# A change to a kernel

A Trainium2 kernel in Tile. Each change is traced through the code before it is run; then its result is given, and at the end why.

## The inputs

From the reference program:

~~~python
D_MODEL = 1024
BATCH = 1
SEQ = 1024
DEPTH = 2
CHUNK = 64
N_EVEN = (DEPTH + 1) // 2
N_ODD = DEPTH // 2
NORM_EPS = 1e-6
RW_WIDTH = D_MODEL // 2
RW_HEAD = 64
RW_HEADS = RW_WIDTH // RW_HEAD
RW_DECAY_LORA = 64
RW_AAA_LORA = 64
RW_GATE_LORA = 128
RW_COLS = 3 * RW_WIDTH + RW_DECAY_LORA + RW_AAA_LORA + RW_GATE_LORA
RW_LN_EPS = 64e-5
MB_WIDTH = D_MODEL // 2
MB_HEAD = 64
MB_HEADS = MB_WIDTH // MB_HEAD
MB_GROUPS = 2
MB_STATE = 128
MB_CONV = 4
MB_CONV_CH = MB_WIDTH + 2 * MB_GROUPS * MB_STATE
MB_COLS = MB_WIDTH + MB_CONV_CH + MB_HEADS
MB_NORM_EPS = 1e-5
EVEN_COLS = RW_COLS + MB_COLS
EVEN_OUT = RW_WIDTH + MB_WIDTH
ML_HEADS = 8
ML_V_WIDTH = D_MODEL
ML_QK_WIDTH = D_MODEL // 2
ML_DV = ML_V_WIDTH // ML_HEADS
ML_DQK = ML_QK_WIDTH // ML_HEADS
ML_GATE_CAP = 15.0
ODD_COLS = 2 * ML_QK_WIDTH + 2 * ML_V_WIDTH + 2 * ML_HEADS
N_MEM = 256
XA_HEADS = 4
XA_HEAD = D_MODEL // XA_HEADS
D_FF = 4 * D_MODEL
kernel_name = 'hybrid_rwkv7_mamba2_mlstm_trunk'
~~~

The reference program's inputs, by name, type and shape:

~~~text
x: float32 [1, 1024, 1024]
mem: float32 [1, 256, 1024]
norm_mix_pre: float32 [2, 1024]
norm_mix_post: float32 [2, 1024]
norm_xa_pre: float32 [2, 1024]
norm_xa_post: float32 [2, 1024]
norm_mem: float32 [2, 1024]
norm_ff_pre: float32 [2, 1024]
norm_ff_post: float32 [2, 1024]
xa_wq: float32 [2, 1024, 1024]
xa_wk: float32 [2, 1024, 1024]
xa_wv: float32 [2, 1024, 1024]
xa_wo: float32 [2, 1024, 1024]
ff_up: float32 [2, 1024, 4096]
ff_down: float32 [2, 4096, 1024]
ev_w_in: float32 [1, 1024, 3336]
ev_w_out: float32 [1, 1024, 1024]
rw_mu: float32 [1, 1792]
rw_w0: float32 [1, 512]
rw_w2: float32 [1, 64, 512]
rw_a0: float32 [1, 512]
rw_a2: float32 [1, 64, 512]
rw_g2: float32 [1, 128, 512]
rw_k_k: float32 [1, 512]
rw_k_a: float32 [1, 512]
rw_r_k: float32 [1, 8, 64]
rw_ln_w: float32 [1, 512]
rw_ln_b: float32 [1, 512]
mb_conv_w: float32 [1, 4, 1024]
mb_conv_b: float32 [1, 1024]
mb_dt_bias: float32 [1, 8]
mb_A_log: float32 [1, 8]
mb_D: float32 [1, 8]
mb_norm_w: float32 [1, 512]
ml_w_in: float32 [1, 1024, 3088]
ml_w_out: float32 [1, 1024, 1024]
ml_b_gates: float32 [1, 16]
ml_norm_w: float32 [1, 1024]
~~~

## The kernel

This version passes the check below. Parts that the changes do not touch are left out, as marked.

~~~python
import math
from contextlib import ExitStack
import numpy as np
import concourse.bass as bass
import concourse.tile as tile
from concourse import mybir
from concourse._compat import with_exitstack
F32 = mybir.dt.float32
F32R = mybir.dt.float32r
AF = mybir.ActivationFunctionType
ALU = mybir.AluOpType
P = 128
T = 1024
D = 1024
NT = T // P
NK = D // P
CH = 64
NCH = T // CH
NORM_EPS = 1e-6
RW_LN_EPS = 64e-5
# ... lines 21 to 28 stand in the diff
    c = np.zeros((P, C_N), np.float32)
    p = np.arange(P)
    s = p % CH
    t = np.arange(CH)
    c[:, C_ID:C_ID + P] = np.eye(P)
# ... lines 34 to 45 stand in the diff
class Trunk:
    def __init__(self, ctx, tc, A):
        self.ctx, self.tc, self.nc, self.A = ctx, tc, tc.nc, A
        nc = self.nc
        self.uid = 0
        self.pt = 0.0
        self.lag = 1.0
        self.wx, self.raw_n = None, 0
        q = "GSSSA"
        self.st0, self.st1, self.ld1, self.ld2, self.ldw = [{"S": nc.sync, "G": nc.gpsimd, "A": nc.scalar}[c].dma_start for c in q]
        self.streams = []
        self.cp = self.pool(ctx, "const")
        self.sm = self.pool(ctx, "small", 4)
        self.ed = self.pool(ctx, "edge", 2)
        self.wr = self.pool(ctx, "wr", 2)
        self.pd = ctx.enter_context(tc.tile_pool(name="pd", bufs=2, space=bass.MemoryType.PSUM))
        self.pm = ctx.enter_context(tc.tile_pool(name="pm", bufs=2, space=bass.MemoryType.PSUM))
        self.ps_n, self.ps_apart = 0, False
        self.dram = ctx.enter_context(tc.tile_pool(name="scratch", bufs=1, space=bass.MemoryType.DRAM))
        self.ct = self.cp.tile([P, C_N], F32, name="ct")
        nc.sync.dma_start(self.ct[:], A["consts"])
        self.pc = self.cp.tile([P, Q_N], F32, name="pc")
        nc.sync.dma_start(self.pc[:], A["pcols"])
        self.nh = self.cp.tile([P, 8], F32, name="nh")
        nc.gpsimd.memset(self.nh[:], -0.5)
        self.ident = self.ct[:, C_ID:C_ID + P]
        self.bones = self.ct[:, C_ONE:C_ONE + P]
    def n(self, s):
        self.uid += 1
        return f"{s}_{self.uid}"
    def pool(self, ctx, name, bufs=1, side=None):
        return ctx.enter_context(self.tc.tile_pool(name=self.n(name), bufs=bufs, reuse_waits="tile", side=side))
    def scratch(self, shape, dt=F32):
        nm = self.n("scr")
        return self.dram.tile(shape, dt, name=nm, tag=nm)
    def xtp(self, pool):
        return [pool.tile([P, NK, T], F32R, name=self.n(s), tag=s) for s in ("xth", "xtl")]
# ... lines 83 to 87 left out
    def psm(self, chain=False):
        self.ps_n += 1
        tag = "pk" if (chain if self.ps_apart else self.ps_n % 2) else "pm"
        return self.pm.tile([P, 512], F32, name=self.n("pm"), tag=tag)
    def bg(self, gen, lat=0.0, first=False, ahead=0):
        s = [self.pt + lat, gen, self.pt, ahead]
        if first:
            self.streams.insert(0, s)
        else:
            self.streams.append(s)
    def _ready(self, s):
        r = s[0]() if callable(s[0]) else s[0]
        return None if r is None else max(r, s[2])
    def _step(self, s):
        try:
# ... lines 103 to 107 left out
            s[0] = y if callable(y) else self.pt + y * self.lag
            s[2] = self.pt
        except StopIteration:
            self.streams.remove(s)
    def tick(self):
        again = True
        while again:
            again = False
            for s in self.streams:
                r = self._ready(s)
                if r is not None and r <= self.pt:
# ... lines 119 to 121 left out
    def until(self, cond):
        while not cond():
            best = None
            for s in self.streams:
                r = self._ready(s)
                if r is not None and (best is None or r < best[0]):
                    best = (r, s)
            assert best is not None, "streams wait for each other"
            self.pt = max(self.pt, best[0])
# ... lines 131 to 133 left out
    def mm(self, out, lhsT, rhs, start=True, stop=True):
        n = 1
        for _, c in rhs.ap[1:]:
            n *= c
        if lhsT.dtype == F32R:
            self.pt += max(0.1225, n / 2400 + 0.003)
        else:
            self.pt += max(0.1, 4 * n / 2400 + 0.02)
        self.nc.tensor.matmul(out, lhsT=lhsT, rhs=rhs, start=start, stop=stop)
    def tr(self, out, in_, ident=None):
        self.pt += 0.1225
        self.nc.tensor.transpose(out, in_, self.ident if ident is None else ident)
    def mm3(self, out, a, b, start, stop):
        self.mm(out, a[0], b[0], start, False)
        self.mm(out, a[0], b[1], False, False)
        self.mm(out, a[1], b[0], False, stop)
# ... lines 150 to 153 left out
    def weights(self, src, scale=None, zero=None, into=None, raw=None):
        nc = self.nc
        self.raw_n += 1
        pool = self.wx if self.wx is not None and self.raw_n % 3 == 0 else self.wr
        if raw is None:
            raw = pool.tile([P, 1024], F32, name=self.n("wr"), tag="wr")
        if zero is not None:
# ... lines 161 to 164 left out
        if into is None:
# ... lines 166 to 169 left out
        if scale is None:
            self.split(w[0], w[1], raw[:])
        else:
            nc.scalar.activation(w[0], raw[:], AF.Copy, scale=scale)
            nc.vector.scalar_tensor_tensor(w[1], raw[:], scale, w[0].bitcast(F32), ALU.mult, ALU.subtract)
        return w
    def wstream(self, specs, ahead=1):
        got = []
        def load(i):
            while len(got) <= min(i, len(specs) - 1):
                s = specs[len(got)]
                got.append(self.weights(**s) if isinstance(s, dict) else self.weights(s))
        def get(i):
            load(i + ahead)
# ... lines 184 to 193 left out
        ps = self.psd()
# ... lines 195 to 205 left out
    def rstd(self, ss, n, eps, cols=1):
        nc = self.nc
        r1 = self.sm.tile([P, cols], F32, name=self.n("r1"), tag=f"r1{cols}")
        nc.gpsimd.tensor_scalar(r1[:], ss, 1.0 / n, eps, ALU.mult, ALU.add)
        r2 = self.sm.tile([P, cols], F32, name=self.n("r2"), tag=f"r2{cols}")
        nc.gpsimd.tensor_tensor(r2[:], r1[:], self.nh[:, :cols], ALU.pow)
        return r2
    def rms(self, src, junk, n=1024):
        ss = self.sm.tile([P, 1], F32, name=self.n("ss"), tag="ss")
        self.nc.scalar.activation(junk, src, AF.Square, accum_out=ss[:])
        return self.rstd(ss[:], n, NORM_EPS)
    def gain(self, row):
        g = self.ed.tile([P, D], F32, name=self.n("gain"), tag="gain", bufs=2)
        self.nc.sync.dma_start(g[:], row_bcast(row, D))
        return g
    def transpose_split(self, x, hi, lo):
        for h in range(2):
            ps = self.psm()
            for j in range(4):
                self.tr(ps[:, 128 * j:128 * j + 128], x[:, 512 * h + 128 * j:512 * h + 128 * j + 128])
            v = ps[:].rearrange("p (k t) -> p k t", t=128)
            self.split(hi[:, 4 * h:4 * h + 4, :], lo[:, 4 * h:4 * h + 4, :], v)
    def prenorm(self, x, gain, xn=None):
        if xn is None:
            xn = self.ed.tile([P, D], F32, name=self.n("xn"), tag="xn")[:]
        r = self.rms(x[:], xn)
        self.nc.vector.scalar_tensor_tensor(xn, x[:], r[:], gain[:], ALU.mult, ALU.mult)
        return xn
    def postnorm(self, ps, xsrc, xdst, gain, y=None):
        nc = self.nc
        xo = self.ed.tile([P, D], F32, name=self.n("xo"), tag="xo")
        nc.sync.dma_start(xo[:], xsrc)
        if y is None:
            y = self.ed.tile([P, D], F32, name=self.n("y"), tag="xn")[:]
        r = self.rms(ps, y)
        nc.vector.scalar_tensor_tensor(y, ps, r[:], gain[:], ALU.mult, ALU.mult)
        nc.vector.tensor_tensor(xo[:], xo[:], y, ALU.add)
        self.st0(xdst, xo[:])
        return xo
    def load_norm(self, src, gain, tiles, cond, free, done):
        yield cond
        x = self.ed.tile([P, D], F32, name=self.n("x"), tag="xo")
        self.nc.sync.dma_start(x[:], src)
        xn = self.prenorm(x, gain)
# ... lines 250 to 252 left out
        self.transpose_split(xn, hi, lo)
        done[0] += 1
    def tail_norm(self, xo, gain, hi, lo, done, lat=5.0, xn=None):
        xn = self.prenorm(xo, gain, xn)
        yield lat
        self.transpose_split(xn, hi, lo)
        done[0] += 1
    def memside(self, l, KP, VP, p1, p2, wx, ahead):
        nc, A = self.nc, self.A
        both = l == 0
# ... lines 263 to 285 left out
        for mt in range(2):
            self.bg(turn_mem(mt))
        self.tick()
        specs = []
        for w in ("xa_wk", "xa_wv", "xa_wqT", "xa_wo") if both else ("xa_wk", "xa_wqT", "xa_wv", "xa_wo"):
            for k in range(NK):
                d = dict(src=A[w][l, 128 * k:128 * k + 128, :])
                if w in ("xa_wk", "xa_wv"):
                    d["scale"] = gm[:, k:k + 1]
                specs.append(d)
        ws = self.wstream(specs, ahead)
        self.until(lambda: done[0] == 2)
        def kv_of(i, w0):
# ... lines 299 to 307 left out
            for mt in range(2):
                kv = p2.tile([P, D], F32, name=self.n("kv"), tag="kv")
                sc = rs[mt][:, i:i + 1]
                if mt:
                    nc.scalar.activation(kv[:], ps[mt][:], AF.Copy, scale=sc)
# ... lines 313 to 315 left out
                self.bg(turn(kv, th[:, :, sl], tl[:, :, sl]), 3.0 + mt)
            ths.append((th, tl))
        def fold(i, w0):
            th, tl = ths[i]
            self.until(lambda: cnt[1] >= 2 * i + 2)
            for h in range(4):
                w = [ws(w0 + 2 * h), ws(w0 + 1 + 2 * h)]
                for mt in range(2):
# ... lines 324 to 342 left out
                    nc.scalar.copy(o[:], ps[:])
# ... lines 344 to 348 left out
        for n_, (f, i) in enumerate(steps):
            f(i, NK * n_)
        self.wx = None
    def mix_tile(self, ps, col, out):
        nc = self.nc
        nc.scalar.activation(out, ps[:], AF.Copy, scale=self.omu[:, col:col + 1])
        nc.vector.scalar_tensor_tensor(out[:, 1:], ps[:, :T - 1], self.pc[:, Q_MU + col:Q_MU + col + 1], out[:, 1:], ALU.mult, ALU.add)
    def newton(self, x, y, u, eng=None):
# ... lines 357 to 359 left out
        nc.vector.tensor_scalar(u, u, -0.5, 1.5, ALU.mult, ALU.add)
        nc.vector.tensor_tensor(y, y, u, ALU.mult)
    def rw_pair(self, p, km, rm, vm, lora, wa, rm64, pool, pt, S):
        nc, pc = self.nc, self.pc
        mul, add = ALU.mult, ALU.add
        col = lambda q: pc[:, q + p:q + p + 1]
        nt = lambda s: self.ed.tile([P, T], F32, name=self.n(s), tag=s)
# ... lines 367 to 369 left out
        sg, a, sq = nt("xo"), nt("gain"), nt("xn")
        for rows, dst, q in ((slice(0, 64), sg, Q_W0), (slice(64, 128), a, Q_A0)):
            for sl in H:
                ps = self.psm()
                self.mm(ps[:], wa[rows, 128 * p:128 * p + 128], lora[rows, sl])
                nc.scalar.activation(dst[:, sl], ps[:], AF.Sigmoid, bias=col(q))
        nc.scalar.activation(sq[:], km[:], AF.Square, scale=col(Q_KK))
        L = nt("xo")
        v3 = lambda x: x.rearrange("p (c t) -> p c t", t=CH)
        nc.vector.tensor_tensor_scan(L[:], rm64[:], sg[:], 0.0, mul, add)
        rkw = self.sm.tile([P, P], F32, name=self.n("rkw"), tag="rkw", bufs=1)
        nc.gpsimd.tensor_scalar(rkw[:], self.bones, col(Q_RK), None, mul)
        yield 2.0
        for sl in H:
            ps = self.psm()
            self.mm(ps[:], self.bones, sq[:, sl])
            nc.vector.tensor_scalar(sq[:, sl], ps[:], 1e-24, None, ALU.max)
        y = nt("xn")
        u = pt.tile([P, T], F32, name=self.n("u"), tag="tmp")
        nc.scalar.activation(y[:], sq[:], AF.Ln)
        nc.scalar.activation(y[:], y[:], AF.Exp, scale=-0.5)
        ar = pool.tile([P, 2, T], F32, name=self.n("ar"), tag="ar")
        eP = ar[:, 1, :]
        nc.scalar.activation(eP, L[:], AF.Exp, scale=-CDEC)
        eN = nt("gain")
        nc.scalar.activation(eN[:], L[:], AF.Exp, scale=CDEC)
        self.newton(sq[:], y[:], u[:])
        yield 4.0
        kn = nt("xo")
        nc.vector.scalar_tensor_tensor(kn[:], km[:], col(Q_KK), y[:], mul, mul)
        bt = nt("xn")
        nc.vector.tensor_tensor(bt[:], kn[:], a[:], mul)
        nc.vector.tensor_tensor(bt[:], bt[:], eN[:], mul)
        yield 3.5
        nc.vector.scalar_tensor_tensor(v3(ar[:, 0, :])[:, :, 1:], v3(kn[:])[:, :, 1:], -1.0, v3(eP)[:, :, 0:CH - 1], mul, mul)
        nc.gpsimd.tensor_scalar(v3(ar[:, 0, :])[:, :, 0], v3(kn[:])[:, :, 0], -1.0, None, mul)
        nc.gpsimd.tensor_copy(self.PC[:, p, :], v3(eP)[:, :, CH - 1])
        nc.gpsimd.tensor_tensor(eP, rm[:], eP, mul)
        k2 = nt("xn")
        nc.scalar.activation(k2[:], a[:], AF.Identity, scale=col(Q_KA), bias=self.oka[:, p:p + 1])
        nc.vector.tensor_tensor(k2[:], k2[:], km[:], mul)
        yield 3.5
        kt = nt("xo")
        nc.vector.tensor_tensor(kt[:], k2[:], eN[:], mul)
        nc.gpsimd.tensor_tensor(k2[:], k2[:], rm[:], mul)
        self.km_free[0] += 1
# ... lines 416 to 423 stand in the diff
                rows = slice(CH * j, CH * j + CH)
                for x in range(2):
                    self.ld1(s[rows, :, x ^ j, :], D4[p, rows, 2 * i + x, :].rearrange("p (c t) -> p c t", t=CH))
        yield 10.0
        bv = nt("xn")
        for sl in H:
            ps = self.psm()
            self.mm(ps[:], rkw[:], k2[:, sl])
            nc.vector.tensor_tensor(bv[:, sl], ps[:], vm[:, sl], mul)
        self.vm_free[0] += 1
        self.st1(S["BV"][:, :, p, :].rearrange("w p t -> p w t"), bv[:].rearrange("p (w t) -> p w t", t=P))
        muv = self.ct[:, C_MU:C_MU + P].unsqueeze(1).broadcast_to([P, 4, P])
        for g in range(4):
            cg = slice(4 * g, 4 * g + 4)
            yield 2.5
            pss = [self.psm() for _ in range(2)]
            for c in range(4):
                for j in range(2):
                    s = slice(CH * j, CH * j + CH)
                    cc = 4 * g + c
                    self.mm(pss[j][:, P * c:P * c + P], st[0][s, cc].rearrange("p a t -> p (a t)"), ar[s, :, CH * cc:CH * cc + CH])
            AB = pt.tile([P, 2, 4, P], F32, name=self.n("AB"), tag="tmp")
            for j in range(2):
                nc.vector.tensor_tensor(AB[:, j], pss[j][:].rearrange("p (c t) -> p c t", t=P), muv, mul)
                self.st1(S["ABK"][cg, :, p, j, :].rearrange("c p t -> p c t"), AB[:, j])
            for i, s in enumerate(st):
                ps = self.psm()
                for c in range(4):
                    self.tr(ps[:, P * c:P * c + P], s[:, 4 * g + c].rearrange("p a t -> p (a t)"))
                tm = pool.tile([P, 4, P], F32, name=self.n("tm"), tag=f"tm{i}")
                nc.scalar.copy(tm[:].rearrange("p c t -> p (c t)"), ps[:])
                self.st1(S["TM"][i, cg, :, p, :].rearrange("c p t -> p c t"), tm[:])
        self.rw_done[0] += 1
    def rw_inverse(self, q, pool, pt, S):
# ... lines 458 to 460 left out
        block = lambda s: self.ed.tile([P, B, B], F32, name=self.n(s), tag="xo") if q else pool.tile([P, B, B], F32, name=self.n(s), tag=s)
# ... lines 462 to 473 left out
        for i in range(1, B):
            if i < 8 and i % 4 == 1 or i >= 8:
                pr = pt.tile([P, B, B], F32, name=self.n("pr"), tag="tmp")
            pv = pr[:, :i, :i]
            nc.vector.tensor_tensor(pv, Ts[:, :i, :i].rearrange("p k j -> p j k"), As[:, :i, i].unsqueeze(1).broadcast_to([P, i, i]), ALU.mult)
            nc.vector.tensor_reduce(Ts[:, i, :i], pv, mybir.AxisListType.X, ALU.add)
# ... lines 480 to 482 left out
        for n_, x in enumerate((Ts, As)):
            for a in range(2):
                for j in range(2):
                    r0 = 64 * a + 32 * j
                    for b in range(2):
                        dst = S["T"][n_, :, CH * j + B * b:CH * j + B * b + B, 2 * q + a, B * b:B * b + B]
                        (nc.scalar if b else nc.sync).dma_start(dst, x[r0 + 16 * b:r0 + 16 * b + 16])
        self.inv_done[0] += 1
        self.inv_t = self.pt + 5.0
    def rw_chunk(self, c, S, pool, sgd, g2):
        nc, ct = self.nc, self.ct
        mul, add = ALU.mult, ALU.add
        w, x = divmod(c, 2)
        cs = slice(CH * x, CH * x + CH)
        NB = 2
# ... lines 498 to 509 stand in the diff
        self.ld2(BK[:].rearrange("p a j t -> p a (j t)"), S["TM"][0, c])
# ... lines 511 to 517 stand in the diff
        ps = self.psm()
        pv = q4(ps[:, :256])
        ps2 = self.psm()
        pv2 = q4(ps2[:, :256])
        for a, j, s, o in heads:
            self.mm(pv[s, a], AB[s, a, j, 0:CH], Tn[s, a])
# ... lines 524 to 530 stand in the diff
        ps = self.psm()
# ... lines 532 to 561 stand in the diff
            pv = q4(ps[:, :256])
            for a, j, s, o in heads:
                self.mm(pv[s, a], BK[:, a, j], UV[:, a, j])
            S1 = pool.tile([P, 4, CH], F32, name=self.n("S"), tag="S")
            pcb = self.PC[:, :, c].unsqueeze(2).broadcast_to([P, 4, CH])
            if S0 is None:
                nc.vector.tensor_tensor(S1[:], pv, pcb, mul)
            else:
                nc.vector.tensor_tensor(S1[:], pv, S0[:], add)
# ... lines 571 to 615 stand in the diff
        nc.vector.tensor_tensor(yc, yc, ps[:], mul)
        self.st1(S["Y"][w, 0], yc)
        self.rp_done[0] += 1
    def yts(self, w):
        if w not in self.yt:
            self.yt[w] = [self.yp.tile([P, NK, P], F32R, name=self.n(s), tag=s) for s in ("yth", "ytl")]
            self.yt_n[w] = 0
        return self.yt[w]
    def yt_part(self, w):
        self.yt_n[w] += 1
        self.yt_t[w] = self.pt + 1.5
    def mb_conv(self, i, ps, pool, S):
        nc, pc = self.nc, self.pc
        e = pool.tile([P, T], F32, name=self.n("ce"), tag="cv")
        col = lambda k: pc[:, Q_CW + 4 * i + k:Q_CW + 4 * i + k + 1]
        nc.scalar.activation(e[:], ps[:], AF.Identity, scale=col(3), bias=pc[:, Q_CB + i:Q_CB + i + 1])
        for d in (1, 2, 3):
            nc.vector.scalar_tensor_tensor(e[:, d:], ps[:, :T - d], col(3 - d), e[:, d:], ALU.mult, ALU.add)
        sg = pool.tile([P, T], F32, name=self.n("cs"), tag="cv")
        nc.scalar.activation(sg[:], e[:], AF.Sigmoid)
        nc.gpsimd.tensor_tensor(e[:], e[:], sg[:], ALU.mult)
        self.st1(S["XBC"][:, :, i, :].rearrange("w p t -> p w t"), e[:].rearrange("p (w t) -> p w t", t=P))
    def rm128(self, pool):
        r = pool.tile([8, T], F32, name=self.n("rm128"), tag="tmp")
# ... lines 640 to 642 left out
    def mb_dt(self, ps, pool, S):
        nc, pc = self.nc, self.pc
        nt = lambda s: pool.tile([8, T], F32, name=self.n(s), tag="cv")
        A8 = self.sm.tile([8, 1], F32, name=self.n("A8"), tag="A8")
        nc.scalar.activation(A8[:], pc[0:8, Q_S + 1:Q_S + 2], AF.Exp)
        nc.vector.tensor_scalar(A8[:], A8[:], -1.0, None, ALU.mult)
        x = nt("ce")
        nc.vector.tensor_scalar(x[:], ps[0:8, :], pc[0:8, Q_S:Q_S + 1], None, ALU.add)
        e = nt("cs")
        nc.vector.scalar_tensor_tensor(e[:], x[:], -1.0, x[:], ALU.mult, ALU.max)
        nc.scalar.activation(e[:], e[:], AF.Exp, scale=-1.0)
        nc.scalar.activation(e[:], e[:], AF.Ln, bias=1.0)
        nc.vector.scalar_tensor_tensor(x[:], x[:], 0.0, e[:], ALU.max, ALU.add)
        self.st1(S["AD"][1], x[:])
        nc.vector.tensor_scalar(e[:], x[:], A8[:], None, ALU.mult)
        r = self.rm128(pool)
        nc.vector.tensor_tensor_scan(x[:], r[:], e[:], 0.0, ALU.mult, ALU.add)
        self.st1(S["AD"][0], x[:])
    def mb_z(self, t, xt, ws, pool, S):
        nc = self.nc
        ts = slice(P * t, P * t + P)
        ps = self.psm()
# ... lines 665 to 671 left out
        self.st1(S["Z"][t], sg[:])
    def mb_window(self, w, S, Db, pool):
        nc, ct = self.nc, self.ct
        mul, add, sub = ALU.mult, ALU.add, ALU.subtract
        ws = slice(P * w, P * w + P)
        b64 = lambda x: x.unsqueeze(2).broadcast_to([P, 8, CH])
        h8 = lambda x: x.rearrange("p (h c) -> p h c", h=8)
        nt = lambda s: pool.tile([P, 512], F32, name=self.n(s), tag=s, bufs=1)
        yield lambda: 0.0 if self.mw_s[0] >= w else None
        xbc = pool.tile([P, 8, P], F32, name=self.n("xbc"), tag="xbc", bufs=1)
        self.ld2(xbc[:], S["XBC"][w])
        z = nt("z")
        self.ld2(z[:], S["Z"][w])
        aB = pool.tile([P, 8, P], F32, name=self.n("aB"), tag="aB", bufs=1)
        ad = S["AD"][0, :, ws]
        self.ld2(aB[:], bass.AP(ad.tensor, ad.offset, [[0, P], [T, 8], [1, P]]))
        a8 = pool.tile([8, 2, P], F32, name=self.n("a8"), tag="a8", bufs=1)
        self.ld2(a8[:], S["AD"][:, :, ws].rearrange("a h t -> h a t"))
        yield 4.5
        ps = self.psm()
        for i in range(2):
            self.tr(ps[:, 8 * i:8 * i + 8], a8[:, i, :], self.ident[0:8, 0:8])
        aT = self.sm.tile([P, 2, 8], F32, name=self.n("aT"), tag="aT")
        nc.vector.tensor_copy(aT[:].rearrange("p a h -> p (a h)"), ps[:, 0:16])
        ps = self.psm()
        for i in range(4):
            self.tr(ps[:, 128 * i:128 * i + 128], xbc[:, i, :])
        xdt, y = nt("xdt"), pool.tile([P, 512], F32, name=self.n("my"), tag="my")
        nc.vector.tensor_tensor(h8(xdt[:]), h8(ps[:]), b64(aT[:, 1, :]), mul)
        nc.vector.tensor_tensor(h8(y[:]), h8(ps[:]), b64(Db[:]), mul)
        ps = self.psm()
        for g in range(2):
            self.tr(ps[:, 128 * g:128 * g + 128], xbc[:, 4 + g, :])
        for g in range(2):
            self.mm(ps[:, 256 + 128 * g:384 + 128 * g], xbc[:, 4 + g, :], xbc[:, 6 + g, :])
        Bt = pool.tile([P, 2, P], F32, name=self.n("Bt"), tag="Bt", bufs=1)
        nc.scalar.copy(Bt[:].rearrange("p g n -> p (g n)"), ps[:, :256])
        CB = pool.tile([P, 2, P], F32, name=self.n("CB"), tag="CB", bufs=1)
        cau = ct[:, C_CAU:C_CAU + P]
        nc.vector.tensor_tensor(CB[:], ps[:, 256:].rearrange("p (g t) -> p g t", g=2), cau.unsqueeze(1).broadcast_to([P, 2, P]), mul)
        ea = self.sm.tile([P, 3, 8], F32, name=self.n("ea"), tag="ea")
        nc.scalar.activation(ea[:, 0, :], aT[:, 0, :], AF.Exp)
        nc.vector.tensor_tensor(ea[:, 1, :], aB[:, :, P - 1], aT[:, 0, :], sub)
        nc.scalar.activation(ea[:, 1, :], ea[:, 1, :], AF.Exp)
        nc.scalar.activation(ea[:, 2, :], aB[:, :, P - 1], AF.Exp)
# ... lines 717 to 719 left out
        nc.scalar.activation(G[:], G[:], AF.Exp)
        for g in range(2):
            gs = slice(4 * g, 4 * g + 4)
            nc.vector.tensor_tensor(G[:, gs, :], G[:, gs, :], CB[:, g, :].unsqueeze(1).broadcast_to([P, 4, P]), mul)
        xde = nt("xde")
        nc.gpsimd.tensor_tensor(h8(xde[:]), h8(xdt[:]), b64(ea[:, 1, :]), mul)
        yield 6.0
        M0 = self.M0
        if w < NT - 1:
            ps = self.psm()
            for g in range(2):
                c = slice(256 * g, 256 * g + 256)
                self.mm(ps[:, c], Bt[:, g, :], xde[:, c])
            M1 = pool.tile([P, 512], F32, name=self.n("M"), tag="M")
            if M0 is None:
                nc.vector.tensor_copy(M1[:], ps[:])
            else:
                nc.gpsimd.tensor_tensor(h8(M1[:]), h8(M0[:]), b64(ea[:, 2, :]), mul)
                nc.vector.tensor_tensor(M1[:], M1[:], ps[:], add)
            self.M0 = M1
        ps = self.psm()
        for h in range(8):
            c = slice(CH * h, CH * h + CH)
            self.mm(ps[:, c], G[:, h, :], xdt[:, c])
        nc.vector.tensor_tensor(y[:], y[:], ps[:], add)
        if M0 is not None:
            ps = self.psm()
            for g in range(2):
                c = slice(256 * g, 256 * g + 256)
                self.mm(ps[:, c], xbc[:, 6 + g, :], M0[:, c])
            t = nt("xde")
            nc.vector.tensor_tensor(h8(t[:]), h8(ps[:]), b64(ea[:, 0, :]), mul)
            nc.gpsimd.tensor_tensor(y[:], y[:], t[:], add)
        nc.gpsimd.tensor_tensor(y[:], y[:], z[:], mul)
        self.mw_s[0] += 1
        ss = self.sm.tile([P, 2], F32, name=self.n("ss2"), tag="ss2")
        jk = nt("xde")
        for g in range(2):
            c = slice(256 * g, 256 * g + 256)
            nc.scalar.activation(jk[:, c], y[:, c], AF.Square, accum_out=ss[:, g:g + 1])
        r = self.rstd(ss[:], 256, MB_EPS, 2)
# ... lines 761 to 764 left out
        ps = self.psm()
        for i in range(4):
            self.tr(ps[:, 128 * i:128 * i + 128], y[:, 128 * i:128 * i + 128])
        nc.scalar.copy(y[:], ps[:])
        self.st1(S["Y"][w, 1], y[:])
        self.mb_done[0] += 1
    def mix_join(self, w, S):
        yield lambda: 0.0 if self.op_done[0] >= w - 1 and self.mw_done[0] >= w and self.rp_done[0] > w and self.mb_done[0] > w else None
        y = self.wr.tile([P, NK, P], F32, name=self.n("yr"), tag="wr")
        nc = self.nc
        self.ld2(y[:].rearrange("p (a k) t -> p a (k t)", a=2), S["Y"][w].rearrange("a p t -> p a t"))
        yield 3.0
        yt = self.yts(w)
        self.split(yt[0][:], yt[1][:], y[:])
        self.yt_part(w)
        self.mw_done[0] += 1
    def outproj(self, w, wo, x_in, x_out, gain):
        ts = slice(P * w, P * w + P)
        yt = self.yt.pop(w)
        ps = self.psd()
        for h in range(2):
            sl = slice(512 * h, 512 * h + 512)
            for k in range(NK):
                self.mm3(ps[:, sl], (yt[0][:, k, :], yt[1][:, k, :]), (wo[k][0][:, sl], wo[k][1][:, sl]), k == 0, k == NK - 1)
        self.postnorm(ps[:], x_in[ts, :], x_out[ts, :], gain)
# ... lines 790 to 796 stand in the diff
        self.km_free, self.vm_free, self.mw_s = [0], [0], [0]
        self.S_c, self.S_t, self.inv_t = 0, 0.0, 0.0
        self.rw_done, self.inv_done, self.ck_done, self.mw_done, self.mb_done = [0], [0], [0], [0], [0]
        self.yt, self.yt_n, self.yt_t = {}, {}, {}
        self.rp_done, self.op_done = [0], [0]
        far = ExitStack()
        self.wb = self.pool(near, "wb", 2, sides[0])
        pt = self.pool(near, "tmp", 2, sides[0])
        pq = self.pool(far, "mq", 1, sides[1])
        self.omu = pq.tile([P, 14], F32, name="omu")
        nc.vector.tensor_scalar(self.omu[:], pc[:, Q_MU:Q_MU + 14], -1.0, 1.0, ALU.mult, ALU.add)
        self.oka = pq.tile([P, 4], F32, name="oka")
        nc.vector.tensor_scalar(self.oka[:], pc[:, Q_KA:Q_KA + 4], -1.0, 1.0, ALU.mult, ALU.add)
        self.PC = pq.tile([P, 4, NCH], F32, name="PC")
        sgd = pq.tile([P, T], F32, name="sgd")
        order = [12, 13]
# ... lines 813 to 821 left out
        lora = p1.tile([P, T], F32, name="lora")
# ... lines 823 to 827 left out
        rm64 = p1.tile([P, T], F32, name="rm64")
# ... lines 829 to 832 left out
        def zeros():
            for c in range(0, NCH, 4):
                for i in range(2):
                    nc.sync.dma_start(S["T"][i, c:c + 4].rearrange("c p a t -> p c (a t)"), zt[:].unsqueeze(1).broadcast_to([P, 4, 256]))
                    yield 12.0
        self.bg(zeros(), 20.0)
        self.mix_tile(pss[0], 12, lora)
        nc.scalar.activation(lora[0:64, :], lora[0:64, :], AF.Tanh)
        self.mix_tile(pss[1], 13, sgd)
        nc.scalar.activation(sgd[:], sgd[:], AF.Sigmoid)
        for q in range(2):
            self.bg(self.rw_inverse(q, p2, pt, S))
        m = []
        def chunks():
            yield lambda: 0.0 if self.rw_done[0] == 4 and self.inv_done[0] >= 1 else None
            c1.close()
            closed[0] = 1
            self.ps_apart = True
# ... lines 851 to 856 stand in the diff
            p = self.pool(far, "w3", 2, sides[1])
            self.yp = self.pool(far, "yt", 2, sides[1])
            Db = p.tile([P, 8], F32, name="Db", bufs=1)
            nc.sync.dma_start(Db[:], row_bcast(A["mb_D"][0], 8))
            for w in range(NT):
                self.bg(self.mb_window(w, S, Db, p))
            for w in range(NT):
                self.bg(self.mix_join(w, S))
        dense, closed = [0], [0]
        self.bg(chunks())
        ws.load(2)
        for n_, i in enumerate(order[2:]):
            w = ws(2 + n_)
            ws.load(3 + n_)
            ps = self.fm(w, xt)
            if i < 14:
                s = ("rm", "km", "vm")[i // 4]
                self.until(lambda: self.vm_free[0] >= i % 4 if s == "vm" else self.km_free[0] >= i % 4 - 1)
                t = p2.tile([P, T], F32, name=self.n(s), tag=s, bufs=1 if s == "vm" else 2)
                self.mix_tile(ps, i, t[:])
                m.append(t)
                if len(m) == 3:
                    self.bg(self.rw_pair(i % 4, m[0], m[1], m[2], lora, wa, rm64, p2, pt, S), first=True)
                    m = []
            else:
                self.mb_conv(i - 14, ps, pt, S)
        w = ws(nw)
        self.until(lambda: closed[0])
        with ExitStack() as ctx:
            pz = self.pool(ctx, "zw", 2, sides[1])
            zw = []
            for j in range(2):
                z = pz.tile([P, 2, 1024], F32R, name=self.n("zw"), tag="zw")
                zw.append(self.weights(A["ev_z"][2 + j], into=(z[:, 0, :], z[:, 1, :])))
            ps = self.fm(w, xt)
            zw = [ws(nw + 1), ws(nw + 2)] + zw
            self.mb_dt(ps, pt, S)
            for t in range(NT):
                self.mb_z(t, xt, zw, pt, S)
# ... lines 896 to 905 left out
        sc = [None if k < 4 else pc[:, Q_MBN + k - 4:Q_MBN + k - 3] for k in range(NK)]
# ... lines 907 to 910 left out
    def mix_end(self, l, near, far, sides, pw, src, scales, x_in, x_out):
        wo = self.w8(pw)
        n = [0]
        def load():
            for k in range(NK):
                self.weights(src[0, P * k:P * k + P, :], scale=scales[k], into=wo[k])
                n[0] += 1
                yield 1.2
        self.bg(load(), first=True)
# ... lines 920 to 922 left out
        for w in range(NT):
            self.until(lambda: self.yt_n.get(w) == 1)
            self.pt = max(self.pt, self.yt_t[w])
# ... lines 926 to 928 left out
    def ml_gates(self, ps, pool, S):
        nc, pc = self.nc, self.pc
        mul, add, sub = ALU.mult, ALU.add, ALU.subtract
        nt = lambda s, n=8: pool.tile([n, T], F32, name=self.n(s), tag=s, bufs=1)
        gs = nt("gs", 40)
        bg = self.sm.tile([40, 1], F32, name=self.n("bg"), tag="bg")
        nc.vector.tensor_scalar(bg[:], pc[0:40, Q_S + 2:Q_S + 3], 1.0 / GATE_CAP, None, mul)
        nc.scalar.activation(gs[:], ps[0:40, :], AF.Tanh, scale=1.0 / GATE_CAP, bias=bg[:])
        nc.vector.tensor_scalar(gs[:], gs[:], GATE_CAP, None, mul)
        e = nt("ge", 40)
        nc.vector.scalar_tensor_tensor(e[32:40], gs[32:40], -1.0, gs[32:40], mul, ALU.max)
        nc.scalar.activation(e[32:40], e[32:40], AF.Exp, scale=-1.0)
        nc.scalar.activation(e[32:40], e[32:40], AF.Ln, bias=1.0)
        nc.vector.scalar_tensor_tensor(e[32:40], gs[32:40], 0.0, e[32:40], ALU.min, sub)
        lf = nt("lf")
        nc.sync.dma_start(lf[:], e[32:40, :])
        li = gs[0:8, :]
        m = nt("gm")
        nc.vector.tensor_tensor_scan(m[:], lf[:], li, 0.0, add, ALU.max)
        rm = nt("rm")
# ... lines 949 to 951 left out
        b = nt("gb")
        nc.vector.tensor_tensor_scan(b[:], rm[:], lf[:], 0.0, mul, add)
        bm = nt("bm")
# ... lines 955 to 959 left out
        si = nt("rm")
        mp = self.sm.tile([8, 8], F32, name=self.n("mp"), tag="mp")
        nc.vector.memset(mp[:], 0.0)
        nc.vector.tensor_copy(mp[:, 1:8], w8(m[:])[:, 0:7, P - 1])
        nc.vector.tensor_tensor(w8(si[:]), w8(bm[:]), mp[:].unsqueeze(2).broadcast_to([8, 8, P]), add)
        nc.scalar.activation(si[:], si[:], AF.Exp)
        nc.sync.dma_start(S["G"][1], si[:])
        ws = nt("gb")
        nc.vector.tensor_tensor(w8(ws[:]), w8(lb[:]), w8(bm[:])[:, :, P - 1:P].broadcast_to([8, 8, P]), add)
        nc.scalar.activation(ws[:], ws[:], AF.Exp)
        nc.sync.dma_start(S["G"][3], ws[:])
        nc.scalar.activation(m[:], m[:], AF.Exp, scale=-1.0)
        nc.sync.dma_start(S["G"][4], m[:])
    def ml_window(self, w, S, pool):
        nc, ct = self.nc, self.ct
        mul, add = ALU.mult, ALU.add
# ... lines 976 to 984 left out
        nc.sync.dma_start(G[:], bass.AP(ap.tensor, ap.offset, [[0, P], [T, 8], [1, P]]))
        sib = pool.tile([P, 4, P], F32, name=self.n("sib"), tag="sib")
        for j in range(2):
            ap = S["G"][1, j:8, ws]
            nc.sync.dma_start(sib[CH * j:CH * j + CH], bass.AP(ap.tensor, ap.offset, [[0, CH], [2 * T, 4], [1, P]]))
# ... lines 990 to 993 left out
        ps = self.psm()
        for i in range(3):
            self.tr(ps[:, 8 * i:8 * i + 8], g3[:, i, :], self.ident[0:8, 0:8])
        gT = self.sm.tile([P, 3, 8], F32, name=self.n("gT"), tag="gT")
        nc.vector.tensor_copy(gT[:].rearrange("p a h -> p (a h)"), ps[:, 0:24])
        for h in range(8):
            nc.vector.tensor_scalar(G[:, h, :], G[:, h, :], gT[:, 0, h:h + 1], 1.0, add, ALU.min)
        nc.scalar.activation(G[:], G[:], AF.Exp)
        cau = ct[:, C_CAU:C_CAU + P].unsqueeze(1)
        nc.gpsimd.tensor_tensor(G[:], G[:], cau.broadcast_to([P, 8, P]), mul)
        qs = pool.tile([P, 4, P], F32, name=self.n("qs"), tag="qs", bufs=1)
        if w > 0:
            nc.vector.tensor_tensor(qs[:], qk[:, 0], sib[:], mul)
        hs = lambda h: slice(CH * (h % 2), CH * (h % 2) + CH)
        ps = self.psm()
        for a in range(4):
            self.tr(ps[:, P * a:P * a + P], qk[:, 1, a, :])
        kw = pool.tile([P, 8, CH], F32, name=self.n("kw"), tag="kw", bufs=1)
        if w < NT - 1:
            nc.vector.tensor_tensor(kw[:], ps[:].rearrange("p (h c) -> p h c", h=8), gT[:, 1, :].unsqueeze(2).broadcast_to([P, 8, CH]), mul)
        yield 5.5
        pss = [self.psm() for _ in range(2)]
        for h in range(8):
            i = h // 2
            self.mm(pss[h % 2][:, P * i:P * i + P], qk[hs(h), 1, i, :], qk[hs(h), 0, i, :])
        for g, ps in enumerate(pss):
# ... lines 1020 to 1023 left out
        if w < NT - 1:
            C1 = pool.tile([P, 4, P + 1], F32, name=self.n("C"), tag="C")
            for g0, gn in ((0, 2), (2, 2)):
                ps = self.psm()
                pv = ps[:, :gn * (P + 1)].rearrange("p (a v) -> p a v", v=P + 1)
                for i in range(gn):
                    for j in range(2):
                        h = 2 * (g0 + i) + j
                        self.mm(pv[hs(h), i, :], kw[:, h, :], v1[:, h, :])
                if C0 is None:
                    nc.vector.tensor_copy(C1[:, g0:g0 + gn, :], pv)
                else:
                    for i in range(gn):
                        a = g0 + i
                        nc.vector.scalar_tensor_tensor(C1[:, a, :], C0[:, a, :], sib[:, a, P - 1:P], pv[:, i, :], mul, add)
# ... lines 1039 to 1041 left out
        y = self.ed.tile([P, 8, P], F32, name=self.n("ly"), tag="xn")
        so = self.ed.tile([P, 8, P], F32, name=self.n("so"), tag="xo")
        nc.sync.dma_start(so[:].rearrange("p h v -> p (h v)"), S["O"][w])
        dn = self.sm.tile([P, 2, 8], F32, name=self.n("dn"), tag="dn")
        for g0, gn in ((0, 3), (1, 3), (6, 1), (7, 1)):
            ps = self.psm()
            pv = ps[:, :gn * (P + 1)].rearrange("p (h v) -> p h v", v=P + 1)
            for i in range(gn):
                h = g0 + 2 * i
                self.mm(pv[:, i, :], G[:, h, :], v1[:, h, :], True, C0 is None)
                if C0 is not None:
                    self.mm(pv[:, i, :], qs[hs(h), h // 2, :], C0[hs(h), h // 2, :], False, True)
            c = slice(g0, g0 + 2 * gn - 1, 2)
            nc.vector.tensor_scalar(dn[:, 0, c], pv[:, :, P], -1.0, None, mul)
            nc.vector.tensor_tensor(dn[:, 0, c], dn[:, 0, c], pv[:, :, P], ALU.max)
            nc.vector.tensor_tensor(dn[:, 0, c], dn[:, 0, c], gT[:, 2, c], ALU.max)
            nc.vector.reciprocal(dn[:, 1, c], dn[:, 0, c])
            nc.vector.tensor_tensor(y[:, c, :], pv[:, :, 0:P], dn[:, 1, c].unsqueeze(2).broadcast_to([P, gn, P]), mul)
        self.mw_y[0] += 1
        ss = self.sm.tile([P, 8], F32, name=self.n("ss8"), tag="ss8")
        for h in range(8):
            nc.scalar.activation(G[:, h, :], y[:, h, :], AF.Square, accum_out=ss[:, h:h + 1])
        r = self.rstd(ss[:], P, NORM_EPS, 8)
# ... lines 1065 to 1072 left out
    def mixer1(self, xt, near, sides, prev, x_in, x_out, cond, _):
        nc, A, pc = self.nc, self.A, self.pc
        S = {"QK": self.scratch([NT, P, 2, 4, P]), "V": self.scratch([NT, P, D]), "O": self.scratch([NT, P, D]), "G": self.scratch([5, 8, T])}
# ... lines 1076 to 1078 left out
        self.rp_done, self.op_done = [0], [0]
# ... lines 1080 to 1140 left out
    def xattn(self, l, near, sides, pw, xa, x_in, x_out, KP, VP):
# ... lines 1142 to 1149 left out
        def pt(t):
# ... lines 1151 to 1170 left out
        for t in range(NT):
# ... lines 1172 to 1180 left out
            sm = self.sm.tile([P, 4], F32, name=self.n("sm"), tag="sm")
            pr.append(self.wr.tile([P, 1024], F32, name=self.n("p"), tag="wr") if t < 2 else p1.tile([P, 1024], F32, name=self.n("p"), tag=f"p{t}"))
# ... lines 1183 to 1187 left out
            pv = pr[t][:].rearrange("p (h m) -> p h m", m=256)
# ... lines 1189 to 1214 left out
    def mlp(self, l, xt, qx, side, x_in, x_out, cond, l_next=None):
# ... lines 1216 to 1248 left out
        def add(ps, t, h, c):
# ... lines 1250 to 1281 left out
        for ps, (t, h) in zip(pss, th):
# ... lines 1283 to 1373 left out
~~~

## The check

Each version is built for the chip and then run in the instruction-level simulator with its race detector on. The run must end, and the outputs must be finite and agree with the reference within bounds. A version can fail by a data race, a semaphore race, a deadlock, NaN or inf, wrong values, a read of memory that it has not written, or a refusal by the build. The simulator fills memory that was never written with NaN and refuses most reads of bytes that still belong to an earlier tile. Tile gives a tile its slot at its first write; tiles of one tag take their slots in the order in which the code first writes them, while other ready work may be reordered; a deadlock over slots is found when the kernel is built.

## Change 1, to the kernel above

~~~diff
--- before.py
+++ after.py
@@ -21,8 +21,8 @@
 MB_EPS = 1e-5
 GATE_CAP = 15.0
 CDEC = math.exp(-0.5)
-C_ID, C_ONE, C_MU, C_M1, C_LEV, C_CAU, C_I64 = 0, 128, 256, 384, 448, 768, 896
-C_N = 960
+C_ID, C_ONE, C_MU, C_CAU, C_LEV = 0, 128, 256, 384, 512
+C_N = 576
 Q_MU, Q_W0, Q_A0, Q_KK, Q_KA, Q_RK, Q_LW, Q_LB, Q_CW, Q_CB, Q_MBN, Q_MLN, Q_S = 0, 14, 18, 22, 26, 30, 34, 38, 42, 74, 82, 86, 94
 Q_N = 97
 def const_table():
@@ -34,12 +34,8 @@
     c[:, C_ONE:C_ONE + P] = (p[:, None] // CH) == (p[None, :] // CH)
     c[:, C_MU:C_MU + CH] = s[:, None] < t[None, :]
     c[:, C_MU + CH:C_MU + 2 * CH] = s[:, None] <= t[None, :]
-    c[:, C_M1:C_M1 + CH] = (s[:, None] // 2 == t[None, :] // 2) & (s[:, None] < t[None, :])
-    for i, m in enumerate((2, 4, 8, 16, 32)):
-        r = (s[:, None] // (2 * m) == t[None, :] // (2 * m)) & ((s[:, None] // m) % 2 == 1) & ((t[None, :] // m) % 2 == 0)
-        c[:, C_LEV + CH * i:C_LEV + CH * (i + 1)] = r
+    c[:, C_LEV:C_LEV + CH] = ((s[:, None] // 32) % 2 == 1) & ((t[None, :] // 32) % 2 == 0)
     c[:, C_CAU:C_CAU + P] = p[:, None] <= p[None, :]
-    c[:, C_I64:C_I64 + CH] = s[:, None] == t[None, :]
     return c
 def row_bcast(ap, n, parts=P):
     return bass.AP(ap.tensor, ap.offset, [[0, parts], [1, n]])
@@ -416,8 +412,8 @@
         D4 = S["FM"]
         for i, x in enumerate((bt, kt, ar[:, 0, :], vm)):
             self.st1(D4[p, :, i, :], x[:] if i != 2 else x)
-        for x in range(2):
-            self.st1(S["AR"][:, :, p, x].rearrange("w p t -> p w t"), ar[:, x].rearrange("p (w t) -> p w t", t=P))
+        self.st1(S["AR0"][:, :, p].rearrange("c p t -> p c t"), v3(ar[:, 0]))
+        self.st1(S["AR1"][:, :, p].rearrange("w p t -> p w t"), ar[:, 1].rearrange("p (w t) -> p w t", t=P))
         st = [pool.tile([P, NCH, 2, CH], F32, name=self.n(s), tag=s) for s in ("bk", "av")]
         for i, s in enumerate(st):
             for j in range(2):
@@ -498,12 +494,16 @@
         q4 = lambda v: v.rearrange("p (a t) -> p a t", a=4)
         nt = lambda s, b=None: pool.tile([P, 4, CH], F32, name=self.n(s), tag=s, bufs=b)
         heads = [(a, j, slice(CH * j, CH * j + CH), slice(CH - CH * j, 2 * CH - CH * j)) for a in range(4) for j in range(2)]
-        yield lambda: 0.0 if self.ck_done[0] >= c + 1 - NB and self.rp_done[0] >= w - 2 else None
+        yield lambda: 0.0 if self.ck_done[0] >= c + 1 - NB and self.rp_done[0] >= w - 1 else None
         if x == 0:
-            self.ar = pool.tile([P, 4, 2, P], F32, name=self.n("car"), tag="car")
-            self.ld2(self.ar[:], S["AR"][w])
-            self.yw = pool.tile([P, 4, P], F32, name=self.n("yw"), tag="yw", bufs=3)
-        ar, yw = self.ar, self.yw
+            self.ar1 = pool.tile([P, 4, P], F32, name=self.n("car"), tag="car")
+            self.ld2(self.ar1[:], S["AR1"][w])
+            self.yw = pool.tile([P, 8, CH], F32, name=self.n("yw"), tag="yw")
+        ar1, yw = self.ar1, self.yw
+        ar0, TB = self.diag[c % 2]
+        hs = (slice(0, CH), slice(CH, P))
+        for j in range(2):
+            self.ld2(ar0[hs[j], :, j, :], S["AR0"][c, hs[j]])
         AB = pool.tile([P, 4, 2, P], F32, name=self.n("cAB"), tag="cAB")
         self.ld2(AB[:], S["ABK"][c])
         BK = pool.tile([P, 4, 2, CH], F32, name=self.n("cBK"), tag="cBK")
@@ -511,7 +511,7 @@
         UV = pool.tile([P, 4, 2, CH], F32, name=self.n("cUV"), tag="cUV")
         self.ld2(UV[:].rearrange("p a j t -> p a (j t)"), S["TM"][1, c])
         yield lambda: self.inv_t if self.inv_done[0] == 2 else None
-        Tn, TT = nt("cT"), nt("cTT")
+        Tn, TT = nt("cT", 1), nt("cTT")
         self.ld2(Tn[:], S["T"][0, c])
         self.ld2(TT[:], S["T"][1, c])
         yield 4.5
@@ -524,7 +524,7 @@
         for a, j, s, o in heads:
             self.mm(pv2[s, a], AB[o, a, j, 0:CH], UV[o, a, j])
         X = nt("cR")
-        nc.vector.tensor_tensor(X[:], pv, ct[:, C_LEV + 4 * CH:C_LEV + 5 * CH].unsqueeze(1).broadcast_to([P, 4, CH]), mul)
+        nc.vector.tensor_tensor(X[:], pv, ct[:, C_LEV:C_LEV + CH].unsqueeze(1).broadcast_to([P, 4, CH]), mul)
         akv = nt("akv")
         nc.scalar.copy(akv[:], pv2)
         yield 1.0
@@ -532,30 +532,26 @@
         pv = q4(ps[:, :256])
         for a, j, s, o in heads:
             self.mm(pv[s, a], X[s, a], TT[s, a])
-        nc.vector.tensor_tensor(TT[:], pv, TT[:], add)
+        for j in range(2):
+            nc.vector.tensor_tensor(TB[hs[j], :, j, :], pv[hs[j]], TT[hs[j]], add)
         yield lambda: self.S_t if self.S_c == c else None
         S0 = self.S0
         R = akv
+        bd = lambda t, a: t[:, a].rearrange("p j t -> p (j t)")
         if S0 is not None:
             ps = self.psm(True)
             pv = q4(ps[:, :256])
-            for a, j, s, o in heads:
-                self.mm(pv[s, a], ar[s, a, 0, cs], S0[s, a])
+            for a in range(4):
+                self.mm(pv[:, a], bd(ar0, a), S0[:, a])
             R = nt("cR")
             nc.vector.tensor_tensor(R[:], pv, akv[:], add)
             yield 0.8
         ps = self.psm(True)
         pv = q4(ps[:, :256])
-        for a, j, s, o in heads:
-            self.mm(pv[s, a], TT[s, a], R[s, a])
+        for a in range(4):
+            self.mm(pv[:, a], bd(TB, a), R[:, a])
         nc.scalar.copy(UV[0:CH, :, 0, :], pv[0:CH])
         nc.vector.tensor_copy(UV[CH:, :, 1, :], pv[CH:])
-        if S0 is not None:
-            ps2 = self.psm(True)
-            pv2 = q4(ps2[:, :256])
-            for a, j, s, o in heads:
-                self.mm(pv2[s, a], S0[s, a], ar[s, a, 1, cs])
-            nc.scalar.copy(yw[:, :, cs], pv2)
         yield 0.8
         if c < NCH - 1:
             ps = self.psm(True)
@@ -571,45 +567,40 @@
                 nc.vector.tensor_tensor(S1[:], S1[:], pcb, mul)
             self.S0, self.S_c, self.S_t = S1, c + 1, self.pt + 1.2
         ps = self.psm(True)
-        pv = q4(ps[:, :256])
+        pv = ps[cs, :].rearrange("p (a j t) -> p a j t", a=4, j=2)
         for a, j, s, o in heads:
-            self.mm(pv[s, a], UV[:, a, j], AB[:, a, j, CH:])
-        if S0 is not None:
-            nc.vector.tensor_tensor(yw[:, :, cs], yw[:, :, cs], pv, add)
-        else:
-            nc.scalar.copy(yw[:, :, cs], pv)
+            if S0 is not None:
+                self.mm(pv[:, a, j], ar1[s, a, cs], S0[s, a], True, False)
+            self.mm(pv[:, a, j], AB[:, a, j, CH:], UV[:, a, j], S0 is None, True)
+        nc.scalar.copy(yw[cs].rearrange("p h v -> p (h v)"), ps[cs, :])
         self.ck_done[0] += 1
         if x == 1:
-            self.bg(self.rw_post(w, yw, S, pool, sgd, g2), 1.0, ahead=0)
-    def rw_post(self, w, yw, S, pool, sgd, g2):
+            self.bg(self.rw_post(w, yw, S, sgd, g2), 1.0)
+    def rw_post(self, w, yw, S, sgd, g2):
         nc, pc = self.nc, self.pc
         mul, add = ALU.mult, ALU.add
-        f = lambda x: x.rearrange("p a t -> p (a t)")
         yield lambda: 0.0 if self.rp_done[0] >= w else None
         t1 = self.ed.tile([P, 2, 512], F32, name=self.n("pt"), tag="xo")
-        t2 = self.ed.tile([P, 2, 512], F32, name=self.n("pt"), tag="xn")
-        yc, bv, sq, y = t1[:, 0, :], t1[:, 1, :], t2[:, 0, :], t2[:, 1, :]
+        sq = self.ed.tile([P, 8, CH], F32, name=self.n("pt"), tag="xn")
+        yc, bv = t1[:, 0, :], t1[:, 1, :]
         self.ld2(bv, S["BV"][w].rearrange("p a t -> p (a t)"))
+        b64 = lambda x: x.unsqueeze(2).broadcast_to([P, 8, CH])
+        st = self.sm.tile([P, 2, 8], F32, name=self.n("st"), tag="st")
+        nc.vector.tensor_reduce(st[:, 0], yw[:], mybir.AxisListType.X, add)
+        nc.vector.tensor_scalar(st[:, 0], st[:, 0], -1.0 / CH, None, mul)
+        nc.vector.tensor_tensor(yw[:], yw[:], b64(st[:, 0]), add)
+        nc.scalar.activation(sq[:], yw[:], AF.Square)
+        nc.vector.tensor_reduce(st[:, 1], sq[:], mybir.AxisListType.X, add)
+        r = self.rstd(st[:, 1], CH, RW_LN_EPS, 8)
+        nc.vector.tensor_tensor(yw[:], yw[:], b64(r[:]), mul)
+        yield 6.0
         ps = self.psm()
-        self.mm(ps[:], self.bones, f(yw[:]))
-        nc.vector.scalar_tensor_tensor(yc, ps[:], -1.0 / CH, f(yw[:]), mul, add)
-        nc.scalar.activation(sq, yc, AF.Square)
-        yield 2.0
-        ps = self.psm()
-        self.mm(ps[:], self.bones, sq)
-        nc.vector.tensor_scalar(sq, ps[:], 1.0 / CH, RW_LN_EPS, mul, add)
-        nc.scalar.activation(y, sq, AF.Ln)
-        nc.scalar.activation(y, y, AF.Exp, scale=-0.5)
-        nc.vector.tensor_tensor(yc, yc, y, mul)
-        nc.vector.tensor_tensor(y, y, y, mul)
-        nc.vector.tensor_tensor(y, y, sq, mul)
-        nc.vector.tensor_scalar(y, y, -0.5, 1.5, mul, add)
-        nc.vector.tensor_tensor(yc, yc, y, mul)
+        for a in range(4):
+            self.tr(ps[:, 128 * a:128 * a + 128], yw[:, 2 * a:2 * a + 2].rearrange("p h v -> p (h v)"))
         for a in range(4):
             c = slice(128 * a, 128 * a + 128)
-            nc.vector.tensor_scalar(yc[:, c], yc[:, c], pc[:, Q_LW + a:Q_LW + a + 1], pc[:, Q_LB + a:Q_LB + a + 1], mul, add)
-        nc.gpsimd.tensor_tensor(yc, yc, bv, add)
-        yield 6.0
+            nc.scalar.activation(yc[:, c], ps[:, c], AF.Identity, scale=pc[:, Q_LW + a:Q_LW + a + 1], bias=pc[:, Q_LB + a:Q_LB + a + 1])
+        nc.vector.tensor_tensor(yc, yc, bv, add)
         ps = self.psm()
         for a in range(4):
             self.mm(ps[:, 128 * a:128 * a + 128], g2[:, 128 * a:128 * a + 128], sgd[:, 128 * w:128 * w + 128])
@@ -790,7 +781,7 @@
         self.op_done[0] += 1
     def mixer0(self, xt, near, sides, prev, x_in, x_out, cond, mem):
         nc, A, pc = self.nc, self.A, self.pc
-        S = {"FM": self.scratch([4, P, 4, T]), "AR": self.scratch([NT, P, 4, 2, P]), "BV": self.scratch([NT, P, 4, P]),
+        S = {"FM": self.scratch([4, P, 4, T]), "AR0": self.scratch([NCH, P, 4, CH]), "AR1": self.scratch([NT, P, 4, P]), "BV": self.scratch([NT, P, 4, P]),
              "ABK": self.scratch([NCH, P, 4, 2, P]), "TM": self.scratch([2, NCH, P, 4, P]), "T": self.scratch([2, NCH, P, 4, CH]),
              "Y": self.scratch([NT, 2, P, 512]), "XBC": self.scratch([NT, P, 8, P]), "Z": self.scratch([NT, P, 512]), "AD": self.scratch([2, 8, T])}
         self.S0 = self.M0 = None
@@ -851,6 +842,11 @@
             p = self.pool(far, "w2", 2, sides[1])
             g2 = p.tile([P, 512], F32, name="g2", bufs=1)
             nc.sync.dma_start(g2[:], A["rw_g2"][0])
+            self.diag = []
+            for i in range(2):
+                self.diag.append([p.tile([P, 4, 2, CH], F32, name=self.n(v), tag=f"{v}{i}", bufs=1) for v in ("car0", "cTB")])
+                for v in self.diag[i]:
+                    nc.gpsimd.memset(v[:], 0.0)
             for c in range(NCH):
                 self.bg(self.rw_chunk(c, S, p, sgd, g2))
             yield lambda: 0.0 if dense[0] else None
~~~

### Trace

1. The hunks, in order.
- Constants: `C_CAU` = 384, `C_LEV` = 512, `C_N` = 576; `C_M1` and `C_I64` are removed. `C_LEV` holds one 64-column mask.
- `rw_pair`: the store to `AR` becomes two stores, to `AR0` (per chunk) and `AR1` (per window).
- `rw_chunk` head: the gate is now `rp_done >= w - 1`. `car` shrinks to [P,4,P]. `yw` becomes [P,8,CH] with the pool's 2 slots. `ar0` and `TB` come from `self.diag[c % 2]`, with two loads into the diagonal blocks of `ar0`.
- `cT` gets 1 slot.
- The mask read moves to `C_LEV:C_LEV + CH`.
- `TT + pv` goes into the diagonal blocks of `TB`. Two loops of eight matmuls each become four 128-row matmuls. The `ps2` block and its copy into `yw` are removed.
- The output product swaps operands and accumulates two matmuls per head into `ps[cs, :]`.
- `rw_post`: reduction along the free axis, `rstd`, four transposes, `Identity` activations.
- Scratch shapes.
- `self.diag`: four [P,4,2,CH] tiles in `w2`, zeroed on GpSimd.

2. Constants. The old read was `C_LEV + 4*CH`, which is i = 4, m = 32: same block of 64 (always true, since s and t are below 64), s // 32 odd, t // 32 even. The new line gives exactly that mask. 512 + 64 = 576 = `C_N`, and `C_CAU` spans 384..511 with no overlap. No printed line uses `C_M1` or `C_I64`; `rw_inverse` lines 458 to 482 are partly left out.

3. Scratch. `S["AR0"][:, :, p]` is [16,128,64], rearranged to [128,16,64], matching `v3(ar[:, 0])`. `S["AR1"][:, :, p]` gives [128,8,128], matching its source. Pairs p = 0..3 fill both tensors, and `chunks` starts only at `rw_done[0] == 4`, so every read follows the stores. `S["AR0"][c, hs[j]]` is [64,4,64], equal to `ar0[hs[j], :, j, :]`.

4. Block-diagonal operands. Who writes the off-diagonal halves? `nc.gpsimd.memset(v[:], 0.0)` does, on SBUF, under the same tile, before `self.bg(self.rw_chunk(...))`. No later line writes them. `bd(ar0, a)` is [128, 128]: row block j meets column block j only, so `pv[s, a]` equals `ar[s, a, 0, cs].T @ S0[s, a]` as before. `TB` follows the same pattern. In the add, `pv[hs[j]]`, `TT[hs[j]]` and the output all start at partition 64j, with one PSUM input.

5. Reuse of `diag`. Chunks c and c + 2 share the tiles. Chunk 2 passes `ck_done >= c + 1 - NB` = 1 only after chunk 0 has emitted its last line, and chunk 15 needs `ck_done >= 14`, so chunks 0..13 are done. The load for c + 2 is therefore traced after the matmuls of c that read `ar0`, and Tile orders it behind them.

6. Slots. `cT` with one slot: Tn(c) is read only in the first matmul group, after `yield 4.5`. Tn(c+1) may be traced before that group, and its load then waits for the group. That group needs AB, Tn(c), UV and two `pm` slots, all loaded earlier or independent of chunk c + 1. No cycle shows; the scheduler lines are partly left out. `yw` with two slots: window w = 2 needs `rp_done >= 1`, so `rw_post(0)`, the last reader of yw(0), is already traced. The tighter gate closes it.

7. Values of the output. Old: yw[(j,v), a, t] = S0ᵀ·ar1 + UVᵀ·AB. New: `pv[:, a, j]` = ar1[s,a,cs]ᵀ·S0[s,a] + AB[:,a,j,CH:]ᵀ·UV[:,a,j], which is the transpose, [t, v]. It lands on partitions 64x..64x+63, columns 128a + 64j, head h = 2a + j. Each group opens with start and closes before the next opens. The next start clears bits only, and the finished columns keep their data. `ps[cs, :]` is written in all 512 columns before the copy, and x = 0 and x = 1 fill the two halves of `yw`.

8. `rw_post`. The mean and variance run over v, and `rstd(st[:, 1], 64, RW_LN_EPS, 8)` uses all 8 columns of `nh`. The same GpSimd `pow` path takes SBUF operands only. `yw[:, 2a:2a+2]` transposes to [(j,v), t], the layout of `bv` and of `Q_LW + a`. All 512 columns of `ps` and `yc` are written. `Identity` with pointer scale and bias from a PSUM source is legal on ScalarE.

9. Neighbours on TensorE in the output loop. Do two different row tiles write one bank and quadrant without a guard? For c = 1 (x = 1, S0 set), the sequence is:
- (a=0, j=0): rows 0..63 to columns 0..63, then rows 0..127 to the same columns.
- (a=0, j=1): rows 64..127 to columns 64..127, then rows 0..127.
- (a=1, j=0): rows 0..63 again.

All outputs sit on partitions 64..127 of one bank. For c = 2 they sit on partitions 0..63, and c = 15 repeats c = 1. So the row tile at 0 and the row tile at 64 share a bank and its quadrants. In the removed block, rows s wrote partitions s, so the two row tiles used different quadrants.

10. How strong is that suspicion? The Trainium skill, "PSUM — Partial Sum Buffer", states that two TensorE writes from different row tiles of one tiling mode into one bank and quadrant raise a collision, and that software must keep them apart. Tile gives two TensorE instructions queue order only. Here the two 64-row matmuls are never adjacent: a 128-row matmul stands between them. The Trainium skill, "TensorE: Matmul & The Clock Gate", states that matmuls start and end in program order and that weight loads overlap a running matmul only when row groups differ. The 128-row matmul uses every row group, so its weights conflict with the 64-row matmul before it, and the next 64-row load conflicts with it. That separates row tile 0 from row tile 64. At c = 0, `S0 is None` leaves only 128-row matmuls. Whether a 64-row and a 128-row matmul count as different row tiles, the Trainium skill does not say beyond "one tiling mode".

11. Removed waits and space. The removed `ps2` block took one `pk` slot and one ScalarE write of `yw`; fewer slots are held now. Per partition, `w2` gains 8 KiB (`diag`) and loses 4 KiB (`car`, 8 to 4), 2 KiB (`yw`, 6 to 4) and 1 KiB (`cT`). `ct` loses 1.5 KiB, and `st` adds 256 bytes. The net change is near zero.

12. Weighing. Shapes, values, first writes and slots close in steps 2 to 8. The riskiest new access is `self.mm(pv[:, a, j], ar1[s, a, cs], S0[s, a], True, False)`, alternating row tiles inside one bank. It is closed by the full-height `self.mm(pv[:, a, j], AB[:, a, j, CH:], UV[:, a, j], S0 is None, True)` that follows each one. If the version fails, a bank conflict there is the likeliest cause, ahead of a slot deadlock on `cT`. The forecast is a pass.

Verdict before the run: it passes the check (chance of passing: 66 in 100).

### Result

The version failed with a data race.

~~~text
PsumBankConflict: PSUM bank conflict (core 0): PE WRITE(pm_675_4068) and the earlier PE WRITE(pm_675_4068) both use PSUM bank 5, partitions 64-95, and nothing orders them: the earlier instruction is PE instruction #2261 and engine PE is only synchronized with PE instructions through #2252. PSUM collision: two Tensor Engine matmuls from different row tiles (stationary operands at SBUF partitions 0 and 64, tiling mode 64x64) write the same PSUM bank quadrant (partitions 64-127 and 64-127) without ordering. The PE array runs different row tiles of one tiling mode concurrently; on trn2 this is NRT error 1004 (PSUM_COLLISION) at 4 or more fp32 columns per matmul and silently wrong sums at 1-2 columns.
Prior Instruction I-4069 :  PE Matmult wait:S[DMAHW7_49]>=496 out=[dt.float32@pm_675_4068_set+32768:[[512, 64], [1, 64]]] in=[dt.float32@S_645_3965_set:[[256, 64], [1, 64]], dt.float32@car_559_3350_set+64:[[512, 64], [1, 64]]] start_tensor_calc=True stop_tensor_calc=False tile_size=(64, 64) tile_position=(0, 64) 
Current Instruction I-4071 :  PE Matmult out=[dt.float32@pm_675_4068_set+32832:[[512, 64], [1, 64]]] in=[dt.float32@S_645_3965_set+16384:[[256, 64], [1, 64]], dt.float32@car_559_3350_set+32832:[[512, 64], [1, 64]]] start_tensor_calc=True stop_tensor_calc=False tile_size=(64, 64) tile_position=(64, 64) 
~~~

## Trying a fix

Step 9 found this fault; step 10 wrongly cleared it. I-4069 (row tile 0) and I-4071 (row tile 64) both write partitions 64-127 of `pm_675_4068`, with PE synchronized only through #2252. The check does not count the 128-row matmul between them as ordering them. Each `j` needs its own bank.

~~~diff
--- before.py
+++ after.py
@@ -567,11 +567,13 @@
                 nc.vector.tensor_tensor(S1[:], S1[:], pcb, mul)
             self.S0, self.S_c, self.S_t = S1, c + 1, self.pt + 1.2
-        ps = self.psm(True)
-        pv = ps[cs, :].rearrange("p (a j t) -> p a j t", a=4, j=2)
+        pss = [self.psm(True) for _ in range(2)]
+        pvs = [q4(t[cs, :256]) for t in pss]
         for a, j, s, o in heads:
             if S0 is not None:
-                self.mm(pv[:, a, j], ar1[s, a, cs], S0[s, a], True, False)
-            self.mm(pv[:, a, j], AB[:, a, j, CH:], UV[:, a, j], S0 is None, True)
-        nc.scalar.copy(yw[cs].rearrange("p h v -> p (h v)"), ps[cs, :])
+                self.mm(pvs[j][:, a], ar1[s, a, cs], S0[s, a], True, False)
+            self.mm(pvs[j][:, a], AB[:, a, j, CH:], UV[:, a, j], S0 is None, True)
+        yv = yw[cs].rearrange("p (a j) v -> p a j v", j=2)
+        for j in range(2):
+            nc.scalar.copy(yv[:, :, j], pvs[j])
         self.ck_done[0] += 1
         if x == 1:
~~~

Bank j now sees only row tile 64j and 128-row matmuls, the pairing that `ml_window` already uses with its heads of one parity. Both banks are `pk` slots, of which there are two; their earlier tiles are read by work traced before, so no slot cycle shows. The copies fill the eight heads of `yw[cs]` by parity. The remaining risk is a fault in the changed `rw_post` that this conflict hid. A pass is likely. Chance of passing: 88 in 100.

The patched version passed the check.

The run confirms that the conflict is gone and that no further fault shows in the check; the patched version was not run on a chip. The patch cures the fault: in this loop the two row tiles no longer share a PSUM tile. "Each `j` needs its own bank" is too strong, since separate quadrants would also do. It gives up the single 512-column copy for two of 256 columns and holds one more `pk` tile.

## Why change 1 failed

The rule comes from the Trainium skill, "PSUM — Partial Sum Buffer": different row tiles of one tiling mode may not write one bank and quadrant unless software orders them. Before the change, `pv2[s, a]` put each row tile's output in its own quadrants, so the shared tile was harmless.

On a chip that page reports error 1004 from 4 columns up, and these matmuls have 64; whether the matmul between prevents the overlap was not run.

The trace in hindsight. Step 10 dismissed the pair that step 9 had found: "That separates row tile 0 from row tile 64." It took a full-height matmul in the queue for a fence. The Trainium skill, "TensorE: Matmul & The Clock Gate", gives program order of starts and ends, but it also has one matmul's drain overlapping the next one's fill, so that order alone does not show that one write is over before the next begins. It also lets a weight load be pulled ahead of running matmuls when it targets the background weight buffer, a case that step 10's "only when row groups differ" leaves out. Step 10 itself quoted that software must keep the tiles apart and that Tile gives queue order only, and the loop prints no wait.

The passing code showed a safe pattern: `pss[j]` in `rw_pair` and `pss[h % 2]` in `ml_window` give each row tile its own PSUM tile. Step 12 repeated the error with "It is closed by the full-height". The sums of step 11 recount correctly, and the slot deadlock on `cT` that step 12 named second did not occur: the patched version keeps `nt("cT", 1)` and passed.

To carry over. When a change moves matmul outputs so that different row tiles of one tiling mode, here 64-row stationary operands at partitions 0 and 64, write the same quadrant of one PSUM bank, check for separate PSUM tiles, separate quadrants or a real wait. The check does not count a full-height matmul queued between them as an ordering, and nothing shown here establishes that it is one on a chip.
